# A change to a kernel

A Trainium2 kernel in raw Bass. Each change is traced through the code before it is run; then its result is given, and at the end why.

## The inputs

From the reference program:

~~~python
D_MODEL = 1024
BATCH = 1
SEQ = 512
DEPTH = 2
GRID_W = 64
CTX_LEN = 256
POOL_W = 256
POOL_WINDOWS = (2, 4, 8, 16)
POOL_GROUP = POOL_W // len(POOL_WINDOWS)
CONV_W = 256
CONV_K = 31
DIFF_W = 256
DIFF_HEADS = 4
DIFF_DH = DIFF_W // (2 * DIFF_HEADS)
NA_W = 256
NA_HEADS = 4
NA_DH = NA_W // NA_HEADS
NA_ROWS = 8
NA_COLS = 16
D_MIX = POOL_W + CONV_W + DIFF_W + NA_W
D_FF = 2816
N_MOD = 9
ROPE_BASE = 10000.0
EPS = 1e-6
LN_EPS = 1e-5
Q_BLOCK = 128
NEG_INF = -1e30
OFF_POOL = 0
OFF_CONV = OFF_POOL + POOL_W
OFF_DIFF = OFF_CONV + 2 * CONV_W
OFF_NA = OFF_DIFF + 3 * DIFF_W
D_IN = OFF_NA + 3 * NA_W
kernel_name = "hybrid_parallel_mixer_dit_block"
_drawn_inputs = setup_inputs
def setup_inputs(seed: int = 0) -> dict:
    key = jax.random.key(seed)
    ks = jax.random.split(key, 23)
    nrm = lambda k, shape, s: jax.random.normal(k, shape, jnp.float32) * s
    L, D = DEPTH, D_MODEL
    return {
        'x': nrm(ks[0], (BATCH, SEQ, D), 1.0),
        'c': nrm(ks[1], (BATCH, D), 1.0),
        'ctx': nrm(ks[2], (BATCH, CTX_LEN, D), 1.0),
        'c_ctx': nrm(ks[3], (D,), 1.0),
        'w_mod': nrm(ks[4], (L, D, N_MOD * D), 0.5 * D ** -0.5),
        'b_mod': nrm(ks[5], (L, N_MOD * D), 0.02),
        'g_norm': 1.0 + nrm(ks[6], (L, 3, D), 0.1),
        'ffn_in': nrm(ks[7], (L, 2, D, 2 * D_FF), D ** -0.5),
        'ffn_out': nrm(ks[8], (L, 2, D_FF, D), D_FF ** -0.5),
        'w_in': nrm(ks[9], (L, D, D_IN), D ** -0.5),
        'w_out': nrm(ks[10], (L, D_MIX, D), D_MIX ** -0.5),
        'pool_w': nrm(ks[11], (L, len(POOL_WINDOWS), POOL_GROUP, POOL_GROUP), POOL_GROUP ** -0.5),
        'pool_scale': 1.0 + nrm(ks[12], (L, POOL_W), 0.1),
        'conv_dw': nrm(ks[13], (L, CONV_K, CONV_W), CONV_K ** -0.5),
        'conv_dw_b': nrm(ks[14], (L, CONV_W), 0.02),
        'conv_ln_g': 1.0 + nrm(ks[15], (L, CONV_W), 0.1),
        'conv_ln_b': nrm(ks[16], (L, CONV_W), 0.02),
        'conv_pw': nrm(ks[17], (L, CONV_W, CONV_W), CONV_W ** -0.5),
        'conv_pw_b': nrm(ks[18], (L, CONV_W), 0.02),
        'diff_lambda': nrm(ks[19], (L, 4, DIFF_DH), 0.1),
        'diff_subln_g': 1.0 + nrm(ks[20], (L, 2 * DIFF_DH), 0.1),
        'na_rpb': nrm(ks[21], (L, NA_HEADS, 2 * NA_ROWS - 1, 2 * NA_COLS - 1), 0.1),
        'g_final': 1.0 + nrm(ks[22], (D,), 0.1),
    }
def setup_inputs(seed=0):
    import zlib
    import numpy as np
    out = dict(_drawn_inputs(seed))
    spreads = {}
    factors = {'pool_scale': 2.944,
     'conv_dw_b': 8.0,
     'conv_ln_g': 3.703,
     'conv_ln_b': 23.158,
     'conv_pw_b': 8.0,
     'diff_lambda': 5.851,
     'diff_subln_g': 3.66,
     'na_rpb': 45.157}
    for name, (base, spread) in spreads.items():
        noise = np.random.default_rng([zlib.crc32(name.encode()), seed]).standard_normal(out[name].shape)
        drawn = base * np.exp(spread * noise) if base else spread * noise
        out[name] = jnp.asarray(drawn.astype(out[name].dtype))
    for name, factor in factors.items():
        out[name] = (out[name] * factor).astype(out[name].dtype)
    return out
~~~

## The kernel

This version passes the check below. Parts that the changes do not touch are left out, as marked.

~~~python
import math
import numpy as np
import concourse.bass as bass
from concourse import mybir
F32 = mybir.dt.float32
F32R = mybir.dt.float32r
ALU = mybir.AluOpType
ACT = mybir.ActivationFunctionType
AX_X = mybir.AxisListType.X
P = 128
D = 1024
LAYERS = 2
LAT = 512
CTX = 256
TOK = LAT + CTX
# ... lines 16 to 20 left out
GRID_W = 64
GRID_H = LAT // GRID_W
NA_COLS = 16
RPB_R = 15
# ... lines 25 to 27 left out
W = 256
WC = W // P
HEADS = 4
DH = 64
DIFF_DH = 32
# ... lines 33 to 37 left out
CONV_A, CONV_G, POOL_U, DIFF_Q, DIFF_K, DIFF_V, NA_Q, NA_K, NA_V = range(0, 18, 2)
Z_UNITS = 18
Z_COLUMNS = [W, 2 * W, 0, 3 * W, 4 * W, 5 * W, 6 * W, 7 * W, 8 * W]
MOD_COLS = 256
# ... lines 42 to 56 left out
        self.name, self.layer, self.half, self.group = name, layer, half, group
# ... lines 58 to 60 left out
def plan_phases():
    out, unit = [], 0
    def add(name, layer, half, group, pairs, kc, tokens):
# ... lines 64 to 67 left out
        out.append(p)
        unit += 2 * pairs
    for layer in range(LAYERS):
        last = layer == LAYERS - 1
# ... lines 72 to 81 left out
def plan_mod_blocks():
    out, block = [], MOD_FIRST
    for p in PHASES:
        n = min(p.pairs - p.after_norm, MOD_ALL - block) if p.name in ("up", "down") else 0
        out.append((block, n))
# ... lines 87 to 89 left out
def segments(p, mods):
    end = mods + p.after_norm
    out = [(0, 1, mods > 0 and not p.after_norm)]
    if end >= p.pairs - 1:
        out.append((1, p.pairs - 1, True))
    elif end > 1:
        out += [(1, end, True), (end, p.pairs - 1, False)]
    else:
# ... lines 98 to 117 stand in the diff
Z_ORDER = [CONV_A // 2, CONV_G // 2, POOL_U // 2, DIFF_Q // 2, DIFF_K // 2, DIFF_V // 2, NA_V // 2, NA_K // 2, NA_Q // 2]
def z_segments(layer):
    if layer < LAYERS - 1:
# ... lines 121 to 124 left out
SEMAPHORES = [
# ... lines 126 to 131 left out
    "rope_tables", "rope_step", "rope_done", "na_scaled", "lam_in", "lam_exp", "lam_step", "lam_ready",
# ... lines 133 to 135 left out
    "v_turned", "v_ready0", "v_ready1", "band_raw", "band_step", "band_ready",
    "scores", "neg_max", "exp", "stat", "sums_inverted", "probs", "half_scaled", "turned", "probs_t", "pv", "tile_out",
    "head_sq", "head_sum", "head_sqrt", "head_rstd", "head_norm", "final", "out_stored",
# ... lines 139 to 141 left out
        self.engine, self.sems, self.n = engine, sems, {}
    def wait(self, name, more=1):
        self.n[name] = self.n.get(name, 0) + more
        self.engine.wait_ge(self.sems[name], self.n[name])
# ... lines 146 to 150 left out
def trunk(nc, xT, cond, w_mod, b_mod, gains, g_final, w_up, w_down, w_in, w_out, pool_w, conv_pw,
          conv_vec, conv_taps, lam_in, subln, rpb, consts, rope, pool_inv, masks, out):
    sems = {name: nc.alloc_semaphore(name) for name in SEMAPHORES}
# ... lines 154 to 156 left out
        at = (at + 31) // 32 * 32 if at is not None else None
# ... lines 158 to 187 left out
    backward = place("backward", [P, P])
# ... lines 189 to 218 left out
    v_sb = place("v_sb", [P, TOK // P, 2 * W], at=at_y + 4 * chunk)
    e_sb = place("e_sb", [P, 4, TOK], at=at_y + 8 * chunk)
    ring = [place(f"probs_t{b}", [P, TOK // P, P], at=at_y + (12 + b) * chunk) for b in range(4)]
# ... lines 222 to 228 left out
    bands = [place(f"band{h}", [P, RPB_R - 1, GRID_W], at=at_free + h * 4 * (RPB_R - 1) * GRID_W) for h in range(3)]
    bands.append(place("band3", [P, RPB_R - 1, GRID_W], at=at_mod + 2 * chunk))
    qk_lo = place("qk_lo", [P, 4, TOK], F32R, at=at_h + DIFF_Q * chunk)
    qk_hi = [place(f"qk_hi{i}", [P, TOK], F32R, at=at)
             for i, at in enumerate((at_h + 4 * CONV_OUT, at_y, at_free + 4 * (WC * CONV_LEN + POOL_LEN), at_y + chunk))]
# ... lines 234 to 236 left out
    stacks = [[place(f"stack{h}{i}", [P, TOK], F32R, at=at) for i, at in enumerate(tiles)] for h, tiles in enumerate(places)]
    mixed = [z[:, POOL_U, :], z[:, POOL_U + 1, :], z[:, 0, :], z[:, 2, :],
             z[:, DIFF_V, :], z[:, DIFF_V + 1, :], z[:, NA_V, :], z[:, NA_V + 1, :]]
    ps = nc.alloc_psum_tensor("ps", [P, 8 * 512], F32)
    slot = [ps[:, 0:1024], ps[:, 1024:2048]]
    turn = ps[:, 2048:3072]
    outs = ps[:, 3072:4096]
    mod_ps = outs[:, 0:2 * MOD_COLS // QUAD]
    mod_turn = outs[:, 2 * MOD_COLS:4 * MOD_COLS].rearrange("p (t c) -> p t c", t=2)
# ... lines 246 to 248 left out
    def spans(tokens):
        return ((0, LAT), (LAT, TOK)) if tokens == TOK else ((0, LAT),)
    def halves(tokens):
        return ((0, LAT, 0), (LAT, TOK, 1)) if tokens == TOK else ((0, LAT // 2, 0), (LAT // 2, LAT, 0))
    def kinds(tokens):
        return tuple(enumerate(spans(tokens)))
    def next_norm(p):
# ... lines 256 to 259 left out
        return (p.layer + 1, 0) if p.layer + 1 < LAYERS else None
# ... lines 261 to 264 left out
    def lam_init(layer):
        return 0.8 - 0.6 * math.exp(-0.3 * layer)
    def y_count(layer, norm):
        return 7 * DC * layer + 2 * DC * (norm + 1)
    def unit_pairs(layer, name):
        return next(p.first // 2 for p in PHASES if p.layer == layer and p.name == name)
# ... lines 271 to 277 stand in the diff
            def load(dst, src, name="inputs"):
                sp.dma_start(dst, src).then_inc(sems[name], 16)
# ... lines 280 to 286 left out
            load(backward[:, :], consts[2])
# ... lines 288 to 304 left out
            def stack_heads(layer):
                scored = scores_before(layer)
                for h in range(HEADS):
# ... lines 308 to 312 left out
                    if h >= 2:
                        sp.wait_ge(sems["scores"], scored + 2 * last_step(layer, "diff", h - 2) + 2)
                    if h == 3:
                        sp.wait_ge(sems["conv_pw"], WC * (layer + 1))
                    for s in range(2):
                        c = h // 2
                        rows = slice(DIFF_DH * ((2 * h + s) % 4), DIFF_DH * ((2 * h + s) % 4) + DIFF_DH)
# ... lines 320 to 322 left out
                        for tile, names in ((stacks[h][s], ("q_hi", "q_hi", "q_lo")), (stacks[h][2 + s], ("k_hi", "k_lo", "k_hi"))):
                            for r, name in enumerate(names):
                                src = parts[name]
                                n = nq if name[0] == "q" else TOK
                                sp.dma_start(tile[DIFF_DH * r:DIFF_DH * r + DIFF_DH, 0:n].bitcast(F32), src.bitcast(F32)).then_inc(sems[f"stacked{h % 2}"], 16)
# ... lines 328 to 352 left out
        def _(pool):
# ... lines 354 to 361 left out
            def mixer(layer, mods_before):
# ... lines 363 to 367 left out
                for g in range(4):
                    a = DH * (g % 2)
                    pool.dma_start(pool_sb[a:a + DH, g // 2, a:a + DH], pool_w[layer, g]).then_inc(sems["mixer_weights"], 16)
# ... lines 371 to 375 left out
                def step(instruction):
# ... lines 377 to 380 left out
                for c, inv in enumerate((act_buf, hid_buf)):
# ... lines 382 to 389 left out
                    if c == 0:
                        step(pool.tensor_tensor(pool_a[DH:P, 1:n - 1], pool_b[DH:P, 0:n - 2], pool_b[DH:P, 2:n], ALU.add))
                        halves = (pool_b, pool_a)
                    else:
                        step(pool.tensor_tensor(pool_a[:, 1:n - 1], pool_b[:, 0:n - 2], pool_b[:, 2:n], ALU.add))
                        step(pool.tensor_tensor(pool_b[:, 2:n - 2], pool_a[:, 0:n - 4], pool_a[:, 4:n], ALU.add))
                        step(pool.tensor_tensor(pool_a[DH:P, 4:n - 4], pool_b[DH:P, 0:n - 8], pool_b[DH:P, 8:n], ALU.add))
                        halves = (pool_b, pool_a)
                    for g, buf in enumerate(halves):
                        rows = slice(DH * g, DH * g + DH)
                        for a, b, at in parts:
                            step(pool.tensor_tensor(inv[rows, a:b], buf[rows, at:at + b - a], inv[rows, a:b], ALU.mult))
# ... lines 402 to 406 left out
                def load_band(h):
                    for s in range(2):
                        first = RPB_PAD + ((layer * HEADS + h) * RPB_R + 1 - s) * RPB_C + RPB_C // 2 - (GRID_W - 1)
                        src = bass.AP(rpb.tensor, first, [[1, GRID_W], [RPB_C, RPB_R - 1], [1, GRID_W]])
                        pool.dma_start(bands[h][GRID_W * s:GRID_W * s + GRID_W, :, :], src).then_inc(sems["band_raw"], 16)
                def mask_band(h, row):
# ... lines 413 to 415 left out
                    pool.tensor_tensor(bands[h][:, :, :], bands[h][:, :, :], m,
                                       (ALU.mult, ALU.add)[row]).then_inc(sems[("band_step", "band_ready")[row]], 1)
                for h in (0, 1, 3):
                    load_band(h)
                def low_parts(chunks):
                    for c in chunks:
                        n_split = (0, 2, 1, 3).index(c)
                        pool.wait_ge(sems["qk_hi"], 4 * layer + n_split + 1)
                        w = TOK if c >= WC or layer < LAYERS - 1 else LAT
# ... lines 425 to 427 left out
                t.wait("band_raw", 16 * 2 * (HEADS - 1))
                for h in (0, 1, 3):
                    for row in range(2):
# ... lines 431 to 437 stand in the diff
                    if k == last_step(layer, "diff", 1) + 3:
                        t.wait("band_raw", 16 * 2)
                        mask_band(2, 0)
                    if k == last_step(layer, "diff", 1) + 4:
                        mask_band(2, 1)
                    keys = slice(LAT, TOK) if ctx else slice(0, TOK)
                    e = (k % 2) * 2 + 1
                    t.wait("sums_inverted")
                    factor = nrsum[:, e - 1:e] if kind == "diff" else rsum[:, e:e + 1]
# ... lines 447 to 460 left out
            for n_phase, (p, (b0, n)) in enumerate(zip(PHASES, MOD_PLAN)):
# ... lines 462 to 476 left out
        def _(act):
            t = Tally(act, sems)
            def split_hi(p, i, s, ahead):
# ... lines 480 to 484 left out
                act.activation(w_hi[s][:, 0:kc, :], raw[s][:, 0:kc, :], ACT.Copy).then_inc(sems["split_hi"], 1)
# ... lines 486 to 493 left out
            def make_y(layer, norm, tokens, after=None):
                t.wait("scale_ready")
                shift = mod_chunk(layer, 3 * norm)
                for half, (a, b, k) in enumerate(halves(tokens)):
                    for m in range(DC):
# ... lines 499 to 506 left out
                        if half == 0:
                            act.activation(y_hi[:, m, a:b], buf[:, a:b], ACT.Copy).then_inc(sems["y_hi"], 1)
# ... lines 509 to 526 left out
            for s in range(2):
                act.wait_ge(sems[raw_loaded[s]], 16)
                act.activation(w_hi[s][:, 0:DC, :], raw[s][:, 0:DC, :], ACT.Copy).then_inc(sems["split_hi"], 1)
            make_y(0, 0, TOK)
            def up(p, mods):
# ... lines 532 to 534 left out
                def body(i, ahead):
                    act.wait_ge(sems["unit_done"], 2 * i + (p.first + 1))
                    act.activation(act_buf[:, 0:n], slot[0][:, 0:n], ACT.Silu).then_inc(sems["slot_free0"], 1)
# ... lines 538 to 540 left out
                    act.activation(h_hi[:, i, 0:n], hid_buf[:, 0:n], ACT.Copy).then_inc(sems["hidden_hi"], 1)
# ... lines 542 to 594 left out
            def qk_hi_part(layer, c):
                w = TOK if c >= WC or layer < LAYERS - 1 else LAT
                act.activation(qk_hi[c][:, 0:w], z[:, DIFF_Q + c, 0:w], ACT.Copy).then_inc(sems["qk_hi"], 1)
            def mix_in(p):
                for a, b, tokens in z_segments(p.layer):
                    for i in range(a, b):
                        func = ACT.Sigmoid if Z_ORDER[i] == CONV_G // 2 else ACT.Copy
                        for s in range(2):
# ... lines 603 to 607 left out
                            act.activation(z[:, 2 * Z_ORDER[i] + s, 0:tokens], slot[s][:, 0:tokens], func).then_inc(sems[slot_free[s]], 1)
                            split_hi(p, i, s, p.kc if i < p.pairs - 1 else p.next_kc)
            def mixer(layer):
                with_ctx = layer < LAYERS - 1
                n = TOK if with_ctx else LAT
                t.wait("lam_in")
                act.activation(lam[:, 2:4], lam[:, 0:2], ACT.Exp).then_inc(sems["lam_exp"], 1)
                def copy_values(k):
                    act.wait_ge(sems["v_turned"], layer * (TOK // P) + k + 1)
                    act.activation(v_sb[:, k, :], turn[:, 0:512], ACT.Copy).then_inc(sems["v_ready0"], 1)
# ... lines 618 to 631 stand in the diff
                def copy_probs(step):
                    n = made[0]
# ... lines 634 to 651 stand in the diff
                copy_values(0)
                copy_values(2)
                act.wait_ge(sems["pool_d"], WC * (layer + 1))
# ... lines 655 to 661 left out
                silu_at = n // CTX + 2
                norm_at = {last_step(layer, "diff", h) + 4: 4 + h // 2 for h in (1, 3)}
                for k in range(len(steps) + 3):
                    turned = steps[k - 2] if 2 <= k < len(steps) + 2 else None
                    closed = steps[k - 3] if k >= 3 else None
                    if k == 1:
                        t.wait("conv_var")
                        act.activation(rstd[:, 0:n], outs[:, 0:n], ACT.Sqrt, bias=eps_t[:, 1:2], scale=1.0 / W).then_inc(sems["conv_sqrt"], 1)
# ... lines 670 to 672 left out
                            buf = (act_buf, hid_buf)[c]
                            act.activation(buf[:, 0:n], buf[:, 0:n], ACT.Silu, bias=cvecs[:, layer, 2, c:c + 1],
                                           scale=cvecs[:, layer, 1, c:c + 1]).then_inc(sems["conv_act"], 1)
# ... lines 676 to 687 stand in the diff
                                       scale=cvecs[:, layer, 4, k:k + 1]).then_inc(sems["pool_out"], 1)
                    if 0 <= k - silu_at - 1 < WC:
                        c = k - silu_at - 1
# ... lines 691 to 693 left out
                    if k in norm_at:
                        act.wait_ge(sems["tile_out"], made[1])
                        act.activation(act_buf[:, 0:n], mixed[norm_at[k]][:, 0:n], ACT.Square).then_inc(sems["head_sq"], 1)
                    if k - 1 in norm_at:
                        t.wait("head_sum")
                        act.activation(hid_buf[:, 0:n], turn[:, 0:n], ACT.Sqrt, bias=eps_t[:, 0:1], scale=1.0 / DH).then_inc(sems["head_sqrt"], 1)
                    if k == len(steps):
# ... lines 701 to 703 left out
                    if k == len(steps) + 1:
# ... lines 705 to 707 left out
                t.wait("head_norm", 2 * n // CTX)
                y_high(4)
                y_high(5)
                act.wait_ge(sems["tile_out"], made[1])
# ... lines 712 to 714 left out
            for p, (b0, mods) in zip(PHASES, MOD_PLAN):
                if p.name == "up":
                    up(p, mods)
                elif p.name == "down":
# ... lines 719 to 721 left out
                elif p.name == "mix_in":
# ... lines 723 to 728 left out
        def _(dve):
# ... lines 730 to 769 left out
            def add_squares(m_first, s, tokens, made):
                if m_first:
                    dve.tensor_copy(ssq[:, 0:tokens], sq[s][:, 0:tokens]).then_inc(sems["sum_squares"], 1)
                else:
                    dve.wait_ge(sems["sum_squares"], made)
# ... lines 775 to 812 left out
            def up(p, b0, mods):
# ... lines 814 to 816 left out
                def body(i, ahead, with_mod):
# ... lines 818 to 828 left out
                    dve.tensor_tensor(hid_buf[:, 0:n], act_buf[:, 0:n], slot[1][:, 0:n], ALU.mult).then_inc(sems["slot_free1"], 1)
# ... lines 830 to 926 left out
            def mix_in(p):
# ... lines 928 to 930 left out
                with_ctx = layer < LAYERS - 1
# ... lines 932 to 946 left out
                def rope(chunk, table, done="rope_step"):
                    half = DIFF_DH // 4
                    part = z[:, chunk, 0:LAT]
                    dve.stream_shuffle(sq[0][:, 0:LAT], part, [d ^ half for d in range(DIFF_DH)]).then_inc(sems["rope_step"], 1)
# ... lines 951 to 960 left out
                for u in range(Z_UNITS):
                    split_lo(p, u // 2, u % 2, p.kc if u < Z_UNITS - 2 else p.next_kc)
                    if u == 3:
# ... lines 964 to 970 left out
                        t.wait("conv_u", WC * (1 + with_ctx))
                    if u >= 3 and u - 3 < len(TAPS):
                        convolve(TAPS[u - 3])
                    if u == 9:
# ... lines 975 to 977 left out
                        for c in range(WC):
                            rope(DIFF_Q + c, 0)
                            if with_ctx:
                                dve.tensor_scalar(z[:, DIFF_Q + c, LAT:TOK], z[:, DIFF_Q + c, LAT:TOK], DIFF_DH ** -0.5, None,
# ... lines 982 to 988 left out
            def mixer(layer):
                with_ctx = layer < LAYERS - 1
                n = TOK if with_ctx else LAT
                lam_sum = mod_acc[:, 1, P:P + 2 * DIFF_DH]
                for k in range(2):
                    dve.tensor_tensor(lam_sum[:, DIFF_DH * k:DIFF_DH * k + DIFF_DH], lam_rows[:, layer, 2 * k, :],
# ... lines 995 to 1004 left out
                def copy_values(k):
                    dve.wait_ge(sems["v_turned"], layer * (TOK // P) + k + 1)
                    dve.tensor_copy(v_sb[:, k, :], turn[:, 512:1024]).then_inc(sems["v_ready1"], 1)
# ... lines 1008 to 1010 left out
                for c in range(WC):
                    for (a, b), at in zip(spans(n), (CONV_LAT, CONV_CTX)):
                        ins = dve.scalar_tensor_tensor((act_buf, hid_buf)[c][:, a:b], outs[:, a:b], -1.0 / W, conv_acc[c][:, at], ALU.mult, ALU.add)
# ... lines 1014 to 1018 left out
                for c in range(WC):
                    ins = dve.tensor_scalar(z[:, NA_Q + c, 0:n], z[:, NA_Q + c, 0:n], DH ** -0.5, None, ALU.mult)
                ins.then_inc(sems["na_scaled"], 1)
# ... lines 1022 to 1028 stand in the diff
                    dve.tensor_reduce(nmax[:, e:e + 1], slot[s][:, keys], AX_X, ALU.max,
                                      negate=True).then_inc(sems["neg_max"], 1)
                def invert_sums(k):
                    e0 = (k % 2) * 2
                    t.wait("exp", 2)
                    if k >= 2 or layer:
                        dve.wait_ge(sems["half_scaled"], scores_before(layer) // 2 + k - 1)
                    if steps[k][0] == "diff":
# ... lines 1037 to 1039 left out
                                          ALU.mult).then_inc(sems["sums_inverted"], 1)
                        t.skip("sums_inverted")
                    else:
# ... lines 1043 to 1049 stand in the diff
                        dve.wait_ge(sems["half_scaled"], scores_before(layer) // 2 + k + 1)
                        ins = dve.scalar_tensor_tensor(e_sb[:, e0, keys], e_sb[:, e0, keys], rsum[:, e0:e0 + 1],
                                                       e_sb[:, e0 + 1, keys], ALU.mult, ALU.add)
# ... lines 1053 to 1055 left out
                def head_norm(c, part):
                    dve.reciprocal(hid_buf[:, part], hid_buf[:, part]).then_inc(sems["head_rstd"], 1)
                    t.wait("head_rstd")
                    dve.scalar_tensor_tensor(mixed[c][:, part], mixed[c][:, part], lam[:, 6:7], hid_buf[:, part],
                                             ALU.mult, ALU.mult).then_inc(sems["head_norm"], 1)
                parts = n // CTX
                for k in range(len(steps) + 3):
                    if 1 <= k <= len(steps):
                        invert_sums(k - 1)
                    if k < len(steps):
                        maxima(k, 0)
                    if k < len(steps):
                        maxima(k, 1)
                    if 1 <= k <= len(steps):
                        scale_probs(k - 1)
                    if 1 <= k <= parts:
                        if k == 1:
                            t.wait("conv_sqrt")
                        part = slice(CTX * (k - 1), CTX * k)
# ... lines 1075 to 1080 left out
                    for first, c in norm_from.items():
                        if 0 <= k - first < parts:
                            if k == first:
                                t.wait("head_sqrt")
                            head_norm(c, slice(CTX * (k - first), CTX * (k - first) + CTX))
                for first, c in norm_from.items():
                    for j in range(parts):
                        if first + j >= len(steps) + 3:
                            if j == 0:
                                t.wait("head_sqrt")
                            head_norm(c, slice(CTX * j, CTX * j + CTX))
                dve.wait_ge(sems["turned"], turned_before(layer + 1))
# ... lines 1093 to 1099 stand in the diff
            def first_sums(blocks):
                for j in blocks:
                    dve.wait_ge(sems[f"mod_first{2 * j + 1}"], 16)
# ... lines 1103 to 1159 left out
        def _(pe):
            t = Tally(pe, sems)
            y_made, hidden, ssq_made, squares_made = [0], [0], [0], [0]
            def product(s, k, kc, rhs_hi, rhs_lo, ranges):
                for n, (w, r) in enumerate(((w_hi, rhs_hi), (w_lo, rhs_hi), (w_hi, rhs_lo))):
                    for a, b, at in ranges:
                        mm = pe.matmul(slot[s][:, at:at + b - a], w[s][:, k, :], r[:, k, a:b],
# ... lines 1167 to 1171 left out
            def norm_reduce(tokens, half):
                a, b, _ = halves(tokens)[half]
                for src, last in ((ssq, False), (sq[1], True)):
                    pe.wait_ge(sems["square" if last else "sum_squares"], (squares_made if last else ssq_made)[0])
                    mm = pe.matmul(turn[:, LAT * half:LAT * half + b - a], ones[:, :], src[:, a:b], start=not last, stop=last)
                mm.then_inc(sems["norm_sum"], 1)
            def run_last(p, b0, with_mod, rhs_hi, rhs_lo):
                i = p.pairs - 1
                (a0, c0, _), (a1, c1, _) = halves(p.tokens)
                for s in range(2):
                    pe.wait_ge(sems["split_lo"], 2 * i + p.first + s + 1)
                    pe.wait_ge(sems[slot_free[s]], p.first // 2 + i)
                    for k in range(p.kc):
                        mm = product(s, k, p.kc, rhs_hi, rhs_lo, [(a0, c0, 0)])
                    mm.then_inc(sems["early_done"], 1)
                if with_mod:
                    mod_reduce(b0 + i)
                for s in range(2):
                    for k in range(p.kc):
# ... lines 1191 to 1194 left out
                        mm = product(s, k, p.kc, rhs_hi, rhs_lo, [(a1, c1, LAT)])
                    mm.then_inc(sems["unit_done"], 1)
                ssq_made[0] += 1
                squares_made[0] += 2
            def run(p, b0, mods, rhs_hi, rhs_lo, ready, made):
                pair0 = p.first // 2
                def body(i, first, with_mod, tokens):
# ... lines 1202 to 1205 left out
                    if first and p.after_norm:
                        parts = [h for h in halves(p.tokens) if h[1] <= tokens]
                        for half, (a, b, _) in enumerate(parts):
                            for step in range(LAG[half] + p.kc):
                                if half == 0 and step == 3 and pair0:
                                    norm_reduce(p.tokens, 1)
                                for s, k in ((0, step), (1, step - LAG[half])):
                                    if 0 <= k < p.kc:
                                        if k == 0 and half == 0:
                                            unit_ready(s)
                                        if s == 0:
                                            pe.wait_ge(sems[ready], made + half * DC + k + 1)
                                        mm = product(s, k, p.kc, rhs_hi, rhs_lo, [(a, b, a)])
                                        if k == p.kc - 1 and half == len(parts) - 1:
                                            mm.then_inc(sems["unit_done"], 1)
                        pe.wait_ge(sems[ready], made + 2 * DC)
                    else:
                        for s in range(2):
                            unit_ready(s)
                            for k in range(p.kc):
                                if first and s == 0:
                                    pe.wait_ge(sems[ready], made + k + 1)
                                mm = product(s, k, p.kc, rhs_hi, rhs_lo, [(a, b, a) for a, b in spans(tokens)])
                            mm.then_inc(sems["unit_done"], 1)
# ... lines 1230 to 1235 left out
                for a, b, with_mod, tokens in parts:
                    if b == p.pairs and (p.name == "mix_out" or p.name == "down" and p.group == 1):
                        run_last(p, b0, with_mod, rhs_hi, rhs_lo)
                    elif b - a == 1:
# ... lines 1240 to 1242 left out
                            body(i, False, with_mod, tokens)
            def mixer(layer):
                with_ctx = layer < LAYERS - 1
# ... lines 1246 to 1252 stand in the diff
                    for c in range(2 * WC):
                        src = z[:, (DIFF_V, DIFF_V + 1, NA_V, NA_V + 1)[c], P * k:P * k + P]
                        mm = pe.transpose(turn[:, 512 * (k % 2) + P * c:512 * (k % 2) + P * c + P], src, ident[:, :])
                    mm.then_inc(sems["v_turned"], 1)
                def pool_product(c):
# ... lines 1258 to 1264 left out
                    for a, b in spans(n):
                        mm = pe.matmul(turn[:, a:b], pool_sb[:, c, :], z[:, POOL_U + c, a:b], start=True, stop=True)
                    mm.then_inc(sems["pool_mm"], 1)
                def conv_pointwise(m):
                    if m == 0:
                        t.wait("conv_act", WC)
                    pe.wait_ge(sems["probs_t"], made[0])
                    for a, b in spans(n):
                        for c in range(WC):
# ... lines 1274 to 1308 stand in the diff
                    else:
                        pe.wait_ge(sems["half_scaled"], scores_before(layer) // 2 + k + 1)
                    if made[0]:
                        pe.wait_ge(sems["probs_t"], made[0])
                    e = (k % 2) * 2 + s
                    for n_key, key in enumerate(range(LAT // P if steps[k][3] else 0, TOK // P)):
                        mm = pe.transpose(turn[:, P * n_key:P * n_key + P], e_sb[:, e, P * key:P * key + P], ident[:, :])
# ... lines 1316 to 1332 stand in the diff
                    pe.wait_ge(sems[slot_free[s]], pairs_done)
                turn_values(0)
                turn_values(1)
                pe.wait_ge(sems["conv_acc"], (layer + 1) * WC * CONV_K)
                for (a, b), at in zip(spans(n), (CONV_LAT, CONV_CTX)):
                    for c in range(WC):
                        mm = pe.matmul(outs[:, a:b], ones[:, :], conv_acc[c][:, at], start=(c == 0), stop=(c == WC - 1))
                mm.then_inc(sems["conv_mean"], 1)
# ... lines 1341 to 1343 left out
                for a, b in spans(n):
                    for c in range(WC):
                        mm = pe.matmul(outs[:, a:b], ones[:, :], e_sb[:, 2 + c, a:b], start=(c == 0), stop=(c == WC - 1))
                mm.then_inc(sems["conv_var"], 1)
                pe.wait_ge(sems["rope_done"], layer + 1)
                pointwise_at = n // CTX + 3
                norm_at = [last_step(layer, "diff", h) + 5 for h in (1, 3)]
                for k in range(len(steps) + 3):
                    turned = steps[k - 2] if 2 <= k < len(steps) + 2 else None
                    closed = steps[k - 3] if k >= 3 else None
# ... lines 1354 to 1357 left out
                    if k - 1 - pointwise_at in range(WC):
                        t.wait("conv_out")
# ... lines 1360 to 1370 stand in the diff
                    if k - pointwise_at in range(WC):
                        conv_pointwise(k - pointwise_at)
                    if k in norm_at:
                        t.wait("head_sq")
                        pe.wait_ge(sems["probs_t"], made[0])
# ... lines 1376 to 1381 stand in the diff
            for b in range(0, MOD_FIRST, 2):
                if b == MOD_FIRST // 2:
# ... lines 1384 to 1389 left out
                for c in range(MOD_COLS // P):
                    for k in range(DC):
                        mm = pe.matmul(mod_start_ps[:, MOD_COLS // P * b + c, :], mod_start[:, b, k, P * c:P * c + P],
                                       cact[:, :, k], start=(k == 0), stop=(k == DC - 1))
            t.wait("inputs", 16 * 11)
            for j in range(MOD_FIRST // 2):
                pe.wait_ge(sems["first_step"], MOD_STEPS * (j + 1))
                for tok in range(2):
                    for c in range(MOD_COLS // P):
                        mm = pe.matmul(mod_start_ps[:, MOD_COLS // P * (2 * j + 1) + c, tok:tok + 1],
                                       mod_start_acc[:, j, tok, P * c:P * c + P], ones[:, 0:1], start=True, stop=True)
            mm.then_inc(sems["mod_sum"], 1)
            y_made[0] += 2 * DC
            for p, (b0, mods) in zip(PHASES, MOD_PLAN):
                if p.name in ("up", "mix_in", "mix_out"):
                    if p.name != "up" or p.group == 0:
                        made = y_made[0] - (DC if p.name == "mix_out" else 2 * DC)
                    run(p, b0 - p.after_norm, mods, y_hi, y_lo, "y_lo", made)
# ... lines 1408 to 1422 left out
def _weight_units(w, groups=1):
    rows, cols = w.shape
    return w.reshape(groups, rows // groups // P, P, cols // P, P).transpose(0, 3, 2, 1, 4)
def _constants():
    pairsum = np.kron(np.eye(2), np.ones((DH, DH))).astype(np.float32)
    backward = np.kron(np.eye(2), np.eye(GRID_W)[::-1]).astype(np.float32)
# ... lines 1429 to 1492 left out
~~~

## The check

Each version is built for the chip and then run in the instruction-level simulator with its race detector on. The run must end, and the outputs must be finite and agree with the reference within bounds. A version can fail by a data race, a semaphore race, a deadlock, NaN or inf, wrong values, a read of memory that it has not written, or a refusal by the build. The simulator fills memory that was never written with NaN and refuses most reads of bytes that still belong to an earlier tile.

## Change 1, to the kernel above

~~~diff
--- before.py
+++ after.py
@@ -98,20 +98,20 @@
         out.append((1, p.pairs - 1, False))
     return out + [(p.pairs - 1, p.pairs, end >= p.pairs)]
 def attention_steps(with_ctx):
-    def diff(h):
-        lat = [("diff", h, (t,), False) for t in range(LAT // P)]
-        if not with_ctx:
-            return lat
-        ctx = [("diff", h, (t,), True) for t in range(CTX // P)]
-        return [lat[0], ctx[0], lat[1], lat[2], lat[3], ctx[1]]
-    def near(h):
-        return [("na", h, (0, 1), False), ("na", h, (2, 3), False)] + [("na", h, (0, 1), True)] * with_ctx
-    out = diff(0)
-    for h in range(1, HEADS):
-        tiles = diff(h)
-        for n, step in enumerate(near(h - 1)):
-            out += tiles[2 * n:2 * n + 2] + [step]
-    return out + near(HEADS - 1)
+    rows = [(t, False) for t in range(LAT // P)] + [(t, True) for t in range(CTX // P)] * with_ctx
+    out = []
+    for c in range(WC):
+        near = [("na", c, t, ctx) for t, ctx in rows]
+        for n, (t, ctx) in enumerate(rows):
+            out += [("diff", 2 * c, t, ctx), ("diff", 2 * c + 1, t, ctx)]
+            if n < len(rows) - 2:
+                out.append(near[n])
+        out += near[len(rows) - 2:]
+    return out
+def tiles_of(step):
+    return 2 if step[0] == "na" else 1
+def closes_pair(step):
+    return step[0] == "na" or step[1] % 2 == 1
 def last_step(layer, kind, head):
     steps = attention_steps(layer < LAYERS - 1)
     return max(k for k, (name, h, _, _) in enumerate(steps) if (name, h) == (kind, head))
@@ -271,7 +271,7 @@
     def scores_before(layer):
         return sum(2 * len(attention_steps(n < LAYERS - 1)) for n in range(layer))
     def turned_before(layer):
-        return sum(sum(len(s[2]) for s in attention_steps(n < LAYERS - 1)) for n in range(layer))
+        return sum(sum(tiles_of(s) for s in attention_steps(n < LAYERS - 1)) for n in range(layer))
     with nc.Block() as block:
         @block.sync
         def _(sp):
@@ -431,7 +431,7 @@
                         mask_band(h, row)
                 low_parts((1, 3))
                 steps = attention_steps(layer < LAYERS - 1)
-                for k, (kind, h, tiles, ctx) in enumerate(steps):
+                for k, (kind, h, tile, ctx) in enumerate(steps):
                     if k == last_step(layer, "diff", 1):
                         pool.wait_ge(sems["stacked1"], 16 * 12 * (2 * layer + 1))
                         load_band(2)
@@ -618,14 +618,14 @@
                 steps = attention_steps(with_ctx)
                 tiles0 = turned_before(layer)
                 step_tiles = []
-                made = [tiles0, tiles0]
+                made = [tiles0, tiles0 // 2]
                 def exponentials(k, s):
-                    kind, h, tiles, ctx = steps[k]
+                    kind, h, tile, ctx = steps[k]
                     keys = slice(LAT, TOK) if ctx else slice(0, TOK)
                     t.wait("neg_max")
                     if k >= 2:
                         before = step_tiles[k - 3] if k >= 3 else tiles0
-                        act.wait_ge(sems["turned"], before + min(s + 1, len(steps[k - 2][2])))
+                        act.wait_ge(sems["turned"], before + min(s + 1, tiles_of(steps[k - 2])))
                     e = (k % 2) * 2 + s
                     act.activation(e_sb[:, e, keys], slot[s][:, keys], ACT.Exp, bias=nmax[:, e:e + 1],
                                    accum_out=esum[:, e:e + 1]).then_inc(sems["exp"], 1)
@@ -634,18 +634,17 @@
                     keys = CTX // P if step[3] else TOK // P
                     t.wait("turned")
                     if n >= 4:
-                        act.wait_ge(sems["pv"], n - 3)
+                        act.wait_ge(sems["pv"], n // 2 - 1)
                     act.activation(ring[n % 4][:, 0:keys, :], turn[:, 0:keys * P].rearrange("p (k q) -> p k q", q=P),
                                    ACT.Copy).then_inc(sems["probs_t"], 1)
                     made[0] += 1
-                def copy_out(step, s):
-                    kind, h, tiles, ctx = step
+                def copy_out(step):
+                    kind, h, tile, ctx = step
                     n = made[1]
-                    rows = slice(DH * (h % 2), DH * (h % 2) + DH)
-                    at = (LAT if ctx else 0) + P * tiles[s]
+                    at = (LAT if ctx else 0) + P * tile
                     t.wait("pv")
-                    act.activation(mixed[(4 if kind == "diff" else 6) + h // 2][rows, at:at + P],
-                                   outs[rows, 512 * (n % 2):512 * (n % 2) + P], ACT.Copy).then_inc(sems["tile_out"], 1)
+                    act.activation(mixed[4 + h // 2 if kind == "diff" else 6 + h][:, at:at + P],
+                                   outs[:, 512 * (n % 2):512 * (n % 2) + P], ACT.Copy).then_inc(sems["tile_out"], 1)
                     made[1] += 1
                 def y_high(m):
                     act.activation(y_hi[:, m, 0:n], mixed[m][:, 0:n], ACT.Copy).then_inc(sems["y_hi"], 1)
@@ -676,12 +675,12 @@
                     for s in range(2):
                         if k < len(steps):
                             exponentials(k, s)
-                        if turned and s < len(turned[2]):
+                        if turned and s < tiles_of(turned):
                             copy_probs(turned)
-                        if closed and s < len(closed[2]):
-                            copy_out(closed, s)
+                        if closed and s == 0 and closes_pair(closed):
+                            copy_out(closed)
                     if k < len(steps):
-                        step_tiles.append((step_tiles[-1] if step_tiles else tiles0) + len(steps[k][2]))
+                        step_tiles.append((step_tiles[-1] if step_tiles else tiles0) + tiles_of(steps[k]))
                     if k < WC:
                         t.wait("pool_mm")
                         act.activation(z[:, POOL_U + k, 0:n], turn[:, 0:n], ACT.Identity,
@@ -1022,7 +1021,7 @@
                 steps = attention_steps(with_ctx)
                 norm_from = {last_step(layer, "diff", h) + 6: 4 + h // 2 for h in (1, 3)}
                 def maxima(k, s):
-                    kind, h, tiles, ctx = steps[k]
+                    kind, h, tile, ctx = steps[k]
                     keys = slice(LAT, TOK) if ctx else slice(0, TOK)
                     e = (k % 2) * 2 + s
                     t.wait("scores")
@@ -1043,7 +1042,7 @@
                         dve.reciprocal(rsum[:, e0:e0 + 2], esum[:, e0:e0 + 2]).then_inc(sems["sums_inverted"], 1)
                         t.wait("sums_inverted")
                 def scale_probs(k):
-                    kind, h, tiles, ctx = steps[k]
+                    kind, h, tile, ctx = steps[k]
                     keys = slice(LAT, TOK) if ctx else slice(0, TOK)
                     e0 = (k % 2) * 2
                     if kind == "diff":
@@ -1093,7 +1092,7 @@
                 for m in range(DC):
                     t.wait("y_hi")
                     if m == DC // 2:
-                        dve.wait_ge(sems["pv"], turned_before(layer + 1))
+                        dve.wait_ge(sems["pv"], turned_before(layer + 1) // 2)
                     dve.tensor_tensor(y_lo[:, m, 0:n], mixed[m][:, 0:n], y_hi[:, m, 0:n].bitcast(F32), ALU.subtract).then_inc(sems["y_lo"], 1)
                 y_made[0] += DC
             t.wait("cond_silu")
@@ -1246,7 +1245,7 @@
                 n = TOK if with_ctx else LAT
                 pairs_done = unit_pairs(layer, "mix_in") + Z_UNITS // 2
                 steps = attention_steps(with_ctx)
-                made = [turned_before(layer), turned_before(layer)]
+                made = [turned_before(layer), turned_before(layer) // 2]
                 def turn_values(k):
                     if k >= 2:
                         t.wait(("v_ready0", "v_ready1")[k % 2])
@@ -1274,35 +1273,37 @@
                             mm = pe.matmul(turn[:, a:b], pw_sb[:, c, P * m:P * m + P], (act_buf, hid_buf)[c][:, a:b],
                                            start=(c == 0), stop=(c == WC - 1))
                     mm.then_inc(sems["conv_pw"], 1)
-                def scores(k, s):
-                    kind, h, tiles, ctx = steps[k]
+                def diff_scores(k, s):
+                    kind, h, tile, ctx = steps[k]
                     if k:
                         t.wait("exp")
-                    if kind == "diff":
-                        tile = tiles[0]
-                        if tile == 0 and not ctx and s == 0:
-                            pe.wait_ge(sems[f"stacked{h % 2}"], 16 * 12 * (2 * layer + h // 2 + 1))
-                    else:
-                        rows = slice(DH * (h % 2), DH * (h % 2) + DH)
-                        q, key, tile = NA_Q + h // 2, NA_K + h // 2, tiles[s]
+                    if tile == 0 and not ctx and s == 0:
+                        pe.wait_ge(sems[f"stacked{h % 2}"], 16 * 12 * (2 * layer + h // 2 + 1))
                     at = (LAT if ctx else 0) + P * tile
-                    band = kind == "na" and not ctx
-                    if band and tile == 0:
-                        if h == 0:
-                            t.wait("na_scaled")
-                        if h < 3:
-                            pe.wait_ge(sems["band_ready"], layer * HEADS + (3, 3, 4)[h])
                     for a, b in spans(TOK)[1 if ctx else 0:]:
-                        if kind == "diff":
-                            mm = pe.matmul(slot[s][:, a:b], stacks[h][s][0:3 * DIFF_DH, at:at + P],
-                                           stacks[h][2 + s][0:3 * DIFF_DH, a:b], start=True, stop=True)
-                        else:
-                            mm = pe.matmul(slot[s][:, a:b], z[rows, q, at:at + P], z[rows, key, a:b],
-                                           start=True, stop=not (band and a == 0))
-                    if band:
+                        mm = pe.matmul(slot[s][:, a:b], stacks[h][s][0:3 * DIFF_DH, at:at + P],
+                                       stacks[h][2 + s][0:3 * DIFF_DH, a:b], start=True, stop=True)
+                    mm.then_inc(sems["scores"], 1)
+                def near_scores(k):
+                    kind, c, tile, ctx = steps[k]
+                    at = (LAT if ctx else 0) + P * tile
+                    if tile == 0 and not ctx:
+                        pe.wait_ge(sems["na_scaled"], layer + 1)
+                        pe.wait_ge(sems["band_ready"], layer * HEADS + 2 * (c + 1))
+                    for a, b in spans(TOK)[1 if ctx else 0:]:
+                        for s in range(2):
+                            if a == 0 or ctx:
+                                t.wait("exp")
+                            rows = slice(DH * s, DH * s + DH)
+                            mm = pe.matmul(slot[s][:, a:b], z[rows, NA_Q + c, at:at + P], z[rows, NA_K + c, a:b],
+                                           start=True, stop=ctx or a > 0)
+                            if ctx:
+                                mm.then_inc(sems["scores"], 1)
+                    if not ctx:
                         j = GRID_H - 2 - 2 * tile
-                        mm = pe.matmul(slot[s][:, 0:LAT], backward[:, :], bands[h][:, j:j + GRID_H, :], start=False, stop=True)
-                    mm.then_inc(sems["scores"], 1)
+                        for s in range(2):
+                            mm = pe.matmul(slot[s][:, 0:LAT], backward[:, :], bands[2 * c + s][:, j:j + GRID_H, :], start=False, stop=True)
+                            mm.then_inc(sems["scores"], 1)
                 def transpose_probs(k, s):
                     if s == 0:
                         t.wait("probs")
@@ -1316,17 +1317,19 @@
                     mm.then_inc(sems["turned"], 1)
                     made[0] += 1
                 def weigh_values(k):
-                    kind, h, tiles, ctx = steps[k]
-                    n_tile = made[1]
-                    pe.wait_ge(sems["probs_t"], n_tile + 1)
-                    if n_tile >= 2:
-                        pe.wait_ge(sems["tile_out"], n_tile - 1)
-                    rows = slice(DH * (h % 2), DH * (h % 2) + DH)
-                    col = (0 if kind == "diff" else W) + DH * h
+                    kind, h, tile, ctx = steps[k]
+                    c = h // 2 if kind == "diff" else h
+                    n_pair = made[1]
+                    pe.wait_ge(sems["probs_t"], 2 * n_pair + 2)
+                    if n_pair >= 2:
+                        pe.wait_ge(sems["tile_out"], n_pair - 1)
+                    at = 512 * (n_pair % 2)
                     keys = range(LAT // P if ctx else 0, TOK // P)
                     for n_key, key in enumerate(keys):
-                        mm = pe.matmul(outs[rows, 512 * (n_tile % 2):512 * (n_tile % 2) + P], v_sb[:, key, col:col + DH],
-                                       ring[n_tile % 4][:, n_key, :], start=(n_key == 0), stop=(key == TOK // P - 1))
+                        for s in range(2):
+                            col = (0 if kind == "diff" else W) + DH * (2 * c + s)
+                            mm = pe.matmul(outs[DH * s:DH * s + DH, at:at + P], v_sb[:, key, col:col + DH],
+                                           ring[(2 * n_pair + s) % 4][:, n_key, :], start=(n_key == 0), stop=(key == TOK // P - 1))
                     mm.then_inc(sems["pv"], 1)
                     made[1] += 1
                 for s in range(2):
@@ -1360,11 +1363,13 @@
                     if k - 1 in norm_at:
                         t.wait("head_sqrt")
                     for s in range(2):
-                        if k < len(steps):
-                            scores(k, s)
-                        if turned and s < len(turned[2]):
+                        if k < len(steps) and steps[k][0] == "diff":
+                            diff_scores(k, s)
+                        elif k < len(steps) and s == 0:
+                            near_scores(k)
+                        if turned and s < tiles_of(turned):
                             transpose_probs(k - 2, s)
-                        if closed and s < len(closed[2]):
+                        if closed and s == 0 and closes_pair(closed):
                             weigh_values(k - 3)
                     if k < WC:
                         pool_product(k)
@@ -1376,6 +1381,8 @@
                         for a, b in spans(n):
                             mm = pe.matmul(turn[:, a:b], pairsum[:, :], act_buf[:, a:b], start=True, stop=True)
                         mm.then_inc(sems["head_sum"], 1)
+                if len(steps) + 2 in norm_at:
+                    t.wait("head_sqrt")
                 t.skip("exp", 2)
                 pe.wait_ge(sems["exp"], t.n["exp"])
             t.wait("cond_silu")
~~~

### Trace

1. Hunks in order.
- `attention_steps` emits per head pair c: diff 2c, diff 2c+1, then a near step that covers both heads of one tile. `tiles_of` and `closes_pair` are added.
- `turned_before` uses `tiles_of`.
- Pool renames a loop variable.
- ACT: `made[1]` counts pairs. `copy_probs` waits on `pv` at `n // 2 - 1`. `copy_out` moves 128 rows per pair.
- DVE renames variables and waits `pv` at half the turned count.
- PE: `scores` becomes `diff_scores` and `near_scores`. `weigh_values` handles a pair. A tail wait on `head_sqrt` is added.

2. Step lists. With ctx, `rows` has 6 entries, so each c gives d,d,na four times (0..11), d,d,d,d (12..15), na,na (16,17); 36 steps in all. Without ctx it is 0..5, four diffs at 6..9, near at 10,11; 24 in all. Tiles: 24 + 2·12 = 48 for layer 0 and 16 + 2·8 = 32 for layer 1. Halves are 24 and 40 cumulatively, the pair counts used by `pv`. Every pair starts at an even tile number, because diff heads come in twos and near adds two.

3. Do last-step offsets still fall inside the loops? `last_step` for diff 1 and 3 is 15 and 33 (layer 0), 9 and 21 (layer 1). ACT's `norm_at` is 19, 37 and 13, 25; its `k - 1 in norm_at` reaches 38 and 26, the last trips. PE's is 20, 38 and 14, 26; its `k - 1` trip at 39 or 27 does not exist. The added `if len(steps) + 2 in norm_at: t.wait("head_sqrt")` supplies that wait (38 and 26), keeping the tally at two per layer and protecting `turn`. DVE's `norm_from` is 21, 39 and 15, 27; the later one lies wholly in the trailing loop, where `first + j >= len(steps) + 3` holds from j = 0 and `head_sqrt` is waited on once.

4. Is the Square input complete? Step 33 closes at k = 36, and ACT squares at 37 after `act.wait_ge(sems["tile_out"], made[1])`. For chunk 4, step 15 closes at 18 and the square is at 19. Both are whole.

5. `near_scores`. Non-ctx waits `exp` at a = 0 for s = 0 and s = 1; ctx waits twice in its single span. That is two per step, as in `diff_scores`, with only k = 0 skipped, matched by `t.skip("exp", 2)`. Could both waits before any `scores` increment hang? They need exp(k-1, 0) and exp(k-1, 1), whose scores and transposes PE issued in iteration k-1. No cycle.

6. Banks in `near_scores`. slot[0] is banks 0,1; slot[1] is 2,3. Issue order is bank 0 (rows 0-63), 2 (rows 64-127), 1, 3, then the band into 0 and 2. The Trainium skill's PSUM page forbids different row tiles in one bank at the same time; neighbouring half-row matmuls always use different banks, and each slot keeps one row half within a step. The start at a = 512 clears bank 1 or 3 only, so the open sums in banks 0 and 2 survive to the band matmul. The increment sits on each slot's last matmul; matmuls complete in program order.

7. Bands. Pool masks heads 0, 1, 3 before its step loop, then head 2 at k = 18, 19 (layer 1: 12, 13). c = 0 waits `layer * HEADS + 2`, so bands 0 and 1; c = 1 waits +4, so all. First near step of c = 1 is 20 (layer 1: 14). Does Pool need PE's step 20 to mask at k = 19? It needs only step 18's sums, whose exp precedes. No cycle. `j` runs 6, 4, 2, 0, with j+8 ≤ 14.

8. Stacks. Heads 0 and 1 are now needed at steps 0 and 1. SP's visible score waits begin at h ≥ 2: scores 30 (step 14) and 32 (step 15), before use at 18 and 19. h = 3 also waits `conv_pw`, produced at k = 6, 7. Lines 308-312 and the stack addresses are left out; nothing printed makes the head 1 load wait for a later step.

9. `weigh_values`. Heads 2c and 2c+1 write outs[0:64] and outs[64:128] in one bank, each with its own start. The PSUM page keeps start effects to the written quadrants, and different column tiles may share a bank, so interleaving is sound. Key counts match: six, or two for ctx. Columns `DH * (2 * c + s)` reproduce the earlier head columns. `pv` is on the last matmul, so both halves are complete.

10. Ring of four. Tile n overwrites n-4, pair n//2-2, closed by `pv` ≥ n//2-1. First trip: tile 4 at k = 5 needs pair 0, weighed at k = 4. Middle: tile 22 (step 17, k = 19) needs pair 9 (steps 14, 15), weighed at 18; tile 24 (k = 20) needs pair 10 (step 16), weighed at 19; tile 26 (k = 22) needs pair 11, weighed at 20. Layer 1 starts at tile 48 and pair 24, same arithmetic. No hang and no early overwrite.

11. outs banks alternate by pair. Pair n waits `tile_out` ≥ n-1, so pair n-2 is copied; ACT copies n while PE fills n+1 in the other bank. Pairs 0 and 1 lack that wait: can conv's variance still be read? PE first waits `probs_t` ≥ 2, and ACT issues the conv Sqrt at k = 1, before its first `copy_probs` at k = 2. Closed.

12. Within an iteration with near steps: PE runs near_scores(k), transpose 0, weigh, transpose 1. ACT runs exp 0, copy_probs, copy_out, exp 1, copy_probs. transpose 1 waits the first copy; copy_out waits the weigh issued before transpose 1; exp 1 waits `turned` for both tiles of step k-2. All go forward. e_sb reuse is thus protected.

13. Tail. y_high(4) writes over v_sb, after ACT has waited every `pv` through copy_out. DVE's m ≥ 4 stores wait `pv` 24 or 40. `mixed` rows: 4 + h//2 with odd h, 6 + c for near: each 128-row chunk is written whole.

14. Weighing. No fault is met in the printed lines. The riskiest new access is the ring overwrite by `copy_probs`, closed by `act.wait_ge(sems["pv"], n // 2 - 1)`. The remaining doubt is the left-out placement of stacks, since heads 0 and 1 now stay live longer. The forecast is a pass.

Verdict before the run: it passes the check (chance of passing: 81 in 100).

### Result

The version passed the check. It also gave the right result on a Trainium2 chip.

## Why change 1 passed

A near version failed with a data race:

~~~text
PsumBankConflict: PSUM bank conflict (core 0): Activation READ(ps) and the earlier PE WRITE(ps) both use PSUM bank 4, partitions 0-31, and nothing orders them: the earlier instruction is PE instruction #12481 and engine Activation is only synchronized with PE instructions through #12475.
Prior Instruction I-16281 :  PE Matmult out=[dt.float32@ps_set+2432:[[4096, 128], [1, 128]]] in=[dt.float32@ident_74_set:[[128, 128], [1, 128]], dt.float32@e_sb_102_set+1920:[[3072, 128], [1, 128]]] start_tensor_calc=True stop_tensor_calc=True is_transpose=True tile_size=(128, 128) tile_position=(0, 0) 
[cut]
~~~

From that version to this one:

~~~diff
--- before.py
+++ after.py
@@ -1382,4 +1382,6 @@
                             mm = pe.matmul(turn[:, a:b], pairsum[:, :], act_buf[:, a:b], start=True, stop=True)
                         mm.then_inc(sems["head_sum"], 1)
+                if len(steps) + 2 in norm_at:
+                    t.wait("head_sqrt")
                 t.skip("exp", 2)
                 pe.wait_ge(sems["exp"], t.n["exp"])
~~~

The weakest place is the last head norm. `attention_steps` now puts the last diff step at 33 (layer 0) or 21, so PE's `norm_at` ends at 38 or 26, the final trip. The wait under `if k - 1 in norm_at` would need trip 39 or 27. In the passing kernel before the change the last diff step was 31 or 20, and that wait fell at 37 or 26, inside the loop.

The added `if len(steps) + 2 in norm_at:` with `t.wait("head_sqrt")` makes up the missing wait. The near version differs only in lacking it. There PE's `head_sqrt` tally leaves layer 0 one short, so layer 1's wait at k = 15 asks for 2, which layer 0 has already met. PE then transposes into `turn` while ACT's Sqrt may still read it.

The message does not name the ACT instruction; this Sqrt is the likely one. The numbers fit: `e_sb_102_set+1920` is e = 2, key 3, the slot of step 13; 2432 is `turn` column 384, bank 4. If #12475 is layer 1's single `head_sum` matmul, two score matmuls and four transposes give #12481.

The rule, from the message and the Trainium skill's PSUM page: two engines on one bank and quadrant must be ordered.

The trace in hindsight. The forecast was right. Step 3 decided it: it found that trip 39 or 27 does not exist and that the added wait keeps "the tally at two per layer".

Step 6 is false in "each slot keeps one row half within a step": the band matmul with `backward[:, :]` contracts all 128 partitions into the same slot. Its order of banks (0, 2, 1, 3, then 0 and 2) is right.

Step 12 puts `near_scores(k)` and transpose 1 in one iteration. No iteration has both, because two steps before a near step there is always a diff step, which has one tile. On the trips with a transpose 1 and `k < len(steps)`, `diff_scores(k, 1)` comes before it, and the order of waits still goes forward.

Step 14 named the ring as the riskiest access; the near run broke at `turn`.

Step 8 (stack loads and addresses) and step 13 (`y_hi` lying over `v_sb`) rest on left-out lines. The pass in the simulator, and the right result on the chip, settle the doubt about the stacks for this version.

To carry over. When a reordered step list moves a consumer to the last loop trip, check that every wait placed one trip later still executes: a missed counted wait also leaves the next layer's waits one short.
